# A change to a kernel

A Trainium2 kernel in raw Bass for eight cores. Each change is traced through the code before it is run; then its result is given, and at the end why.

## The inputs

From the reference program:

~~~python
D_MODEL = 1024
BATCH = 1
SEQ = 2048
DEPTH = 1
N_MIXERS = 2
ATTN_HEADS = 16
ATTN_KV_HEADS = 2
ATTN_HEAD_DIM = 64
WINDOW = 128
BLOCK = 128
ATTN_QKV_WIDTH = (ATTN_HEADS + 2 * ATTN_KV_HEADS) * ATTN_HEAD_DIM
MLSTM_HEADS = 8
MLSTM_QK_DIM = 64
MLSTM_V_DIM = 128
CHUNK = 64
MLSTM_IN_WIDTH = MLSTM_HEADS * (2 * MLSTM_QK_DIM + 2 * MLSTM_V_DIM) + 2 * MLSTM_HEADS
D_FF = 2816
CONV_WIDTH = 3
PLE_DIM = 256
LN_EPS = 1e-5
ALPHA = (2.0 * DEPTH) ** 0.25
BETA = (8.0 * DEPTH) ** -0.25
kernel_name = "hybrid_swa_sink_mlstm_convffn_deepnorm"
N_ATTN_LAYERS = _n_layers_of(0)
N_MLSTM_LAYERS = _n_layers_of(1)
_drawn_inputs = setup_inputs
def setup_inputs(seed: int = 0) -> dict:
    key = jax.random.key(seed)
    ks = jax.random.split(key, 24)
    nrm = lambda k, shape: jax.random.normal(k, shape, jnp.float32)
    NA, NM = N_ATTN_LAYERS, N_MLSTM_LAYERS
    f_bias = jnp.broadcast_to(jnp.linspace(3.0, 6.0, MLSTM_HEADS, dtype=jnp.float32), (NM, MLSTM_HEADS))
    mlstm_b_gates = jnp.concatenate(
        [0.1 * nrm(ks[8], (NM, MLSTM_HEADS)), f_bias + 0.1 * nrm(ks[9], (NM, MLSTM_HEADS))], axis=-1)
    return {
        "x": nrm(ks[0], (BATCH, SEQ, D_MODEL)),
        "p": nrm(ks[1], (DEPTH, BATCH, SEQ, PLE_DIM)),
        "attn_w_qkv": nrm(ks[2], (NA, D_MODEL, ATTN_QKV_WIDTH)) * D_MODEL ** -0.5,
        "attn_b_qkv": 0.02 * nrm(ks[3], (NA, ATTN_QKV_WIDTH)),
        "attn_sinks": 0.5 * nrm(ks[4], (NA, ATTN_HEADS)),
        "attn_w_o": nrm(ks[5], (NA, ATTN_HEADS * ATTN_HEAD_DIM, D_MODEL)) * (ATTN_HEADS * ATTN_HEAD_DIM) ** -0.5 * BETA,
        "mlstm_w_in": nrm(ks[6], (NM, D_MODEL, MLSTM_IN_WIDTH)) * D_MODEL ** -0.5,
        "mlstm_b_gates": mlstm_b_gates,
        "mlstm_w_out": nrm(ks[7], (NM, MLSTM_HEADS * MLSTM_V_DIM, D_MODEL)) * (MLSTM_HEADS * MLSTM_V_DIM) ** -0.5 * BETA,
        "ln1_g": 1.0 + 0.02 * nrm(ks[10], (DEPTH, D_MODEL)),
        "ln1_b": 0.02 * nrm(ks[11], (DEPTH, D_MODEL)),
        "ffn_w_up": nrm(ks[12], (DEPTH, D_MODEL, 2 * D_FF)) * D_MODEL ** -0.5,
        "ffn_conv_w": nrm(ks[13], (DEPTH, CONV_WIDTH, 2 * D_FF)) * CONV_WIDTH ** -0.5,
        "ffn_conv_b": 0.02 * nrm(ks[14], (DEPTH, 2 * D_FF)),
        "ffn_w_down": nrm(ks[15], (DEPTH, D_FF, D_MODEL)) * D_FF ** -0.5 * BETA,
        "ple_w": nrm(ks[16], (DEPTH, PLE_DIM, D_MODEL)) * PLE_DIM ** -0.5,
        "ple_gate_w": nrm(ks[17], (DEPTH, D_MODEL, D_MODEL)) * D_MODEL ** -0.5,
        "ple_gate_b": 0.02 * nrm(ks[18], (DEPTH, D_MODEL)),
        "ln2_g": 1.0 + 0.02 * nrm(ks[19], (DEPTH, D_MODEL)),
        "ln2_b": 0.02 * nrm(ks[20], (DEPTH, D_MODEL)),
    }
def setup_inputs(seed=0):
    import zlib
    import numpy as np
    out = dict(_drawn_inputs(seed))
    spreads = {}
    factors = {'attn_b_qkv': 5.879,
     'attn_sinks': 5.822,
     'ln1_g': 2.987,
     'ln1_b': 2.894,
     'ffn_conv_b': 6.984,
     'ple_gate_b': 64.0,
     'ln2_g': 8.07,
     'ln2_b': 8.379}
    for name, (base, spread) in spreads.items():
        noise = np.random.default_rng([zlib.crc32(name.encode()), seed]).standard_normal(out[name].shape)
        drawn = base * np.exp(spread * noise) if base else spread * noise
        out[name] = __import__('jax').numpy.asarray(drawn.astype(out[name].dtype))
    for name, factor in factors.items():
        out[name] = (out[name] * factor).astype(out[name].dtype)
    return out
~~~

## The kernel

This version passes the check below. Parts that the changes do not touch are left out, as marked.

~~~python
from contextlib import ExitStack
import numpy as np
import concourse.bass as bass
from concourse import mybir
F32 = mybir.dt.float32
F32R = mybir.dt.float32r
ALU = mybir.AluOpType
ACT = mybir.ActivationFunctionType
P = 128
CORES = 8
SEQ, D = 2048, 1024
HEADS, KV, HD = 16, 2, 64
PAIRS = HEADS // KV
FF, PLE = 2816, 256
WINDOW, CONV = 128, 3
KT = D // P
NF = FF // P
HALF = 512
TOK = SEQ // CORES
TB = TOK // P
HALO = CONV - 1
NQ = HALO + TOK
NK = WINDOW + NQ
HK = HALO + P
HR = HALO * PAIRS
# ... lines 26 to 30 left out
ORDER = ([("k", 0), ("q", 0), ("v", 0)] + [("q", j) for j in range(1, PAIRS)] + [("p", 0)]
# ... lines 32 to 34 left out
UNIT = {name: u for u, name in enumerate(ORDER)}
EARLY = 3
RAW = 6
SPLIT = 6
# ... lines 39 to 45 left out
C_BK = C_BQ + PAIRS
C_BV = C_BK + 1
C_END = C_BV + 1
# ... lines 49 to 51 left out
T_END = T_REAL + 1
H_DIST = 0
# ... lines 54 to 56 left out
H_END = H_SINK + KV
Z_PARTS = [(0, 4), (4, 6), (6, 7), (7, 8)]
ZN_PARTS = [(0, 1), (1, 4), (4, 7), (7, 8)]
# ... lines 60 to 65 left out
def build(nc, xT, pT_in, w_qkv, w_o, w_ple, w_gate, w_up, w_down, columns, tables, halo_tables, sinks,
# ... lines 67 to 70 left out
    with ExitStack() as ctx:
# ... lines 72 to 81 left out
        def new(name, shape, dt=F32):
            return nc.alloc_sbuf_tensor_at(name, shape, dt, offset=room(size(shape)))
        def share(*tensors):
            place = room(max(sum(size(s) for _, s, _ in ts) for ts in tensors))
            made = []
            for ts in tensors:
                o = place
                for name, shape, dt in ts:
                    made.append(nc.alloc_sbuf_tensor_at(name, shape, dt, offset=o))
                    o += size(shape)
            return made
        raw = [new(f"raw{i}", [P, 1024]) for i in range(RAW)]
        split = [[new(f"w{i}{part}", [P, 1024], F32R) for part in ("h", "l")] for i in range(SPLIT)]
        x_raw = new("x_raw", [P, KT, NK])
        xh, xl, x1h, x1l = share([("xh", [P, KT, NK], F32R), ("xl", [P, KT, NK], F32R)],
                                 [("x1h", [P, KT, NQ], F32R), ("x1l", [P, KT, NQ], F32R)])
        qh, ql, g2_b, b2_b, gelu0, gelu1, acth0, acth1, acth2, acth3, actl0, actl1, actl2, actl3, tap0, tap1 = share(
            [("qh", [P, PAIRS, NQ], F32R), ("ql", [P, PAIRS, NQ], F32R)],
            [("g2_b", [P, D], F32), ("b2_b", [P, D], F32)] + [(f"gelu{i}", [P, TOK], F32) for i in range(2)]
            + [(f"act{part}{i}", [P, TOK], F32R) for part in "hl" for i in range(ACTS)]
# ... lines 102 to 108 stand in the diff
        gelu, tap = (gelu0, gelu1), (tap0, tap1)
        ks = [new(f"k{part}", [P, NK], F32R) for part in ("h", "l")]
# ... lines 111 to 117 stand in the diff
        g1_b, b1_b, gate_bb = new("g1_b", [P, D]), new("b1_b", [P, D]), new("gate_bb", [P, D])
        cols, table = new("cols", [P, C_END]), new("table", [P, T_END])
        hal = new("hal", [P, H_END])
# ... lines 121 to 127 stand in the diff
        hsink, hm, hbias, hsmx, hesink, hden, hrden = (
            new(n, [P, KV]) for n in ("hsink", "hm", "hbias", "hsmx", "hesink", "hden", "hrden"))
        hmean, hvar = new("hmean", [P, HALO]), new("hvar", [P, HALO])
        hz, hsq = new("hz", [P, KT, HALO]), new("hsq", [P, KT, HALO])
        mhalf = new("mhalf", [P, HALO])
        stats, mv = new("stats", [P, TB, KT, 6]), new("mv", [P, TB, 2])
        rstd, shift = new("rstd", [P, TB, 1]), new("shift", [P, TB, 1])
        bank = [ctx.enter_context(nc.psum_tensor(f"bank{i}", [P, HALF], F32)) for i in range(8)]
        def sem(name):
            return ctx.enter_context(nc.semaphore(name))
        raw_in = [sem(f"raw_in{i}") for i in range(RAW)]
        early_in = [[sem(f"early_in{u}{i}") for i in range(2)] for u in range(EARLY)]
        early_hi, early_lo = sem("early_hi"), [sem("early_lo0"), sem("early_lo1")]
        x_in = [sem(f"x_in{i}") for i in range(KT)]
        cols_in, table_in, sinks_in, hal_in, p_in = (sem("cols_in"), sem("table_in"), sem("sinks_in"), sem("hal_in"),
                                                 sem("p_in"))
        rows1_in, rows2_in = sem("rows1_in"), sem("rows2_in")
        w_hi, w_lo_gp, w_lo_ve, w_used = sem("w_hi"), sem("w_lo_gp"), sem("w_lo_ve"), sem("w_used")
        const_ok, ident_ok, ones_ok = sem("const_ok"), sem("ident_ok"), sem("ones_ok")
        x_hi, x_lo, p_hi, p_lo = sem("x_hi"), sem("x_lo"), sem("p_hi"), sem("p_lo")
# ... lines 148 to 156 stand in the diff
        ple_ps, ple_ok = sem("ple_ps"), sem("ple_ok")
        z_ok, z_turned, z_read, ln1_ok, zn_ve, zn_act = sem("z_ok"), sem("z_turned"), sem("z_read"), sem("ln1_ok"), sem("zn_ve"), \
            sem("zn_act")
        x1_turned, x1_sum, x1_hi, x1_lo = sem("x1_turned"), sem("x1_sum"), sem("x1_hi"), sem("x1_lo")
        ln1_var, ln1_rstd, ln2_var, ln2_rstd, hz_var, hz_rstd = (sem("ln1_var"), sem("ln1_rstd"), sem("ln2_var"),
                                                                 sem("ln2_rstd"), sem("hz_var"), sem("hz_rstd"))
        hz_ps, hz_mean, hz_sq, hz_sum, hz_hi, hz_lo = (sem("hz_ps"), sem("hz_mean"), sem("hz_sq"), sem("hz_sum"), sem("hz_hi"),
                                                        sem("hz_lo"))
        gate_ps, gate_sum, gate_sig, resid, rows1_ok = (sem("gate_ps"), sem("gate_sum"), sem("gate_sig"), sem("resid"),
                                                        sem("rows1_ok"))
# ... lines 167 to 174 stand in the diff
            end = end or n + 1
            if n == KT - 1:
                return bank[B_O[0]][:, b * P:(b + 1) * P]
            return bank[rows_bank(b, n // 4)][:, n % 4 * P:(n % 4 + end - n) * P]
        def q_bank(j):
            return bank[B_Q[(j + 1) % 2]]
# ... lines 181 to 184 left out
        def low_done(u):
            return (w_lo_ve, lows_before(u + 1, True)) if low_on_vector(u) else (w_lo_gp, lows_before(u + 1, False))
        def blocks(w):
            return w[:, :].rearrange("p (k m) -> p k m", k=KT)
        def f32(ap):
            return ap.bitcast(F32)
        block = ctx.enter_context(nc.Block())
        @block.sync
        def _(sp):
            def load(u):
# ... lines 195 to 198 left out
                elif u >= RAW:
                    sp.wait_ge(*low_done(u - RAW))
                sp.dma_start(raw[u % RAW][:, :], weights[kind](i)).then_inc(raw_in[u % RAW], 16)
            def load_early(u, i):
                kind, n = ORDER[u]
                sp.dma_start(raw[u][:, i * HALF:(i + 1) * HALF],
                             weights[kind](n)[:, i * HALF:(i + 1) * HALF]).then_inc(early_in[u][i], 16)
# ... lines 206 to 231 left out
            for b, half, done, count in ((0, 1, y_ve, 1), (0, 0, y_gp, 1), (1, 0, y_ve, 2), (1, 1, y_ve, 3)):
                sp.wait_ge(done, count)
                sp.dma_start(out[b, :, half * HALF:(half + 1) * HALF],
                             y[:, b, half * HALF:(half + 1) * HALF]).then_inc(stored, 16)
            sp.wait_ge(stored, 16 * 2 * TB)
        @block.tensor
        def _(pe):
            def mm3(o, a, b, start, stop):
                pe.matmul(o, a[0], b[0], start=start, stop=False, skip_group_check=True)
                pe.matmul(o, a[0], b[1], start=False, stop=False, skip_group_check=True)
                return pe.matmul(o, a[1], b[0], start=False, stop=stop, skip_group_check=True)
            def stationary(u, o, x, x_ready=None):
                if u >= EARLY:
                    pe.wait_ge(*low_done(u))
                w = split[u % SPLIT]
                for k in range(KT):
                    if u < EARLY and k % (KT // 2) == 0:
                        pe.wait_ge(early_lo[k * 2 // KT], u + 1)
                    if x_ready == x_lo:
                        pe.wait_ge(x_lo, k + 1)
                    if x_ready == o_lo and k == PAIRS - 1:
                        pe.wait_ge(o_lo, PAIRS)
                    last = mm3(o, [blocks(w[i])[:, k, :] for i in range(2)], [x[i](k) for i in range(2)],
                               k == 0, k == KT - 1)
# ... lines 256 to 267 stand in the diff
                if j >= 1:
                    pe.wait_ge(logits_ok, TB * j)
                for b in range(TB):
                    for n, (a, e) in enumerate(((0, 0), (0, 1), (1, 0))):
                        for h in range(KV):
                            last = pe.matmul(bank[B_QK[h]][:, b * 2 * P:(b + 1) * 2 * P],
                                             qs[a][h * HD:(h + 1) * HD, j, HALO + b * P:HALO + (b + 1) * P],
                                             ks[e][h * HD:(h + 1) * HD, HALO + b * P:HALO + (b + 2) * P],
                                             start=n == 0, stop=n == 2, skip_group_check=True)
                last.then_inc(qk_ps, 1)
            def turn_v():
# ... lines 279 to 286 stand in the diff
                    if j >= 1:
                        pe.wait_ge(probT_ok[b], j)
                    for kt in range(2):
                        for h in range(KV):
                            last = pe.transpose(bank[B_PT[b]][:, (2 * kt + h) * P:(2 * kt + h + 1) * P],
                                                prob[:, b, h, kt * P:(kt + 1) * P], ident[:, :])
# ... lines 293 to 320 stand in the diff
                last.then_inc(h_qk, 1)
# ... lines 322 to 355 stand in the diff
            def keep_warm(n):
                for _ in range(n):
                    pe.matmul(bank[B_O[1]][:, 0:P], ones[:, :], ones[:, :], start=True, stop=True, skip_group_check=True)
            def project_o(n):
# ... lines 360 to 365 stand in the diff
            def turn_z(n):
                pe.wait_ge(z_ok, n + 1)
                if n == Z_PARTS[1][1]:
                    pe.wait_ge(z_read, 2)
                for b in range(TB):
# ... lines 371 to 375 left out
            def turn_x1(k):
                if k == 1:
                    pe.wait_ge(ple_ok, 2 * TB - 1)
# ... lines 379 to 385 left out
            def halo_mean(src):
                pe.matmul(bank[B_HALO][:, 0:KT * HALO], ones[:, :], src, start=True, stop=True,
                          skip_group_check=True).then_inc(hz_ps, 1)
            def gates(k):
                u = UNIT["g", k]
                pe.wait_ge(*low_done(u))
# ... lines 392 to 412 left out
            def down(f):
                pe.wait_ge(*low_done(UNIT["d", f]))
# ... lines 415 to 420 left out
                last.then_inc(w_used, 1)
            def down_last():
                def wait_for(f):
                    pe.wait_ge(*low_done(UNIT["d", f]))
# ... lines 425 to 431 left out
                for half in range(2):
                    for f in range(NF - LATE, NF):
                        last = down_part(f, 1, half)
                    last.then_inc(down_ps, 1)
# ... lines 436 to 468 stand in the diff
                    turn_z(n - 1)
            embed(1, 0, 0)
            turn_z(KT - 1)
            embed(1, 0, 1)
# ... lines 473 to 477 left out
            for k in range(KT):
# ... lines 479 to 481 left out
                if k == 0:
                    pe.wait_ge(ple_ok, 2 * TB)
# ... lines 484 to 495 left out
        def _(sc):
            def copy(o, i):
                return sc.activation(o, i, ACT.Copy)
            def high(kind, i):
                u = UNIT[kind, i]
                sc.wait_ge(raw_in[u % RAW], 16 * (u // RAW + (u % RAW >= EARLY)))
                if u >= SPLIT:
                    sc.wait_ge(w_used, u - SPLIT + 1)
                copy(split[u % SPLIT][0][:, :], raw[u % RAW][:, :]).then_inc(w_hi, 1)
            def x_high(k):
                sc.wait_ge(x_in[k], 16)
                copy(xh[:, k, :], x_raw[:, k, :]).then_inc(x_hi, 1)
            def q_high(j):
                sc.wait_ge(q_sum, j + 1)
                copy(qh[:, j, :], q_bank(j)[:, 0:NQ]).then_inc(q_hi, 1)
            def exps(j):
                for b in range(TB):
                    sc.wait_ge(logits_ok, j * TB + b + 1)
                    for h in range(KV):
# ... lines 515 to 523 stand in the diff
                    sc.activation(hprob[0:HR, h, :], hprob[0:HR, h, :], ACT.Exp, scale=hal[0:HR, H_SLOPE + h:H_SLOPE + h + 1],
                                  bias=hbias[0:HR, h:h + 1], accum_out=hden[0:HR, h:h + 1])
                sc.activation(hesink[0:HR, :], hsmx[0:HR, :], ACT.Exp).then_inc(h_exp, 1)
            def prob_out(j):
# ... lines 528 to 543 stand in the diff
                copy(split[u][0][:, s], raw[u][:, s]).then_inc(early_hi, 1)
            sc.wait_ge(ones_ok, 1)
            sc.activation(hesink[0:HR, :], ones[0:HR, 0:KV], ACT.Exp)
            for k in range(KT):
# ... lines 548 to 551 left out
            high_early(1, 1)
            sc.wait_ge(k_sum, 1)
            copy(ks[0][:, :], bank[B_Q[0]][:, 0:NK]).then_inc(k_hi, 1)
            high_early(2, 0)
# ... lines 556 to 593 stand in the diff
            for k in range(3):
                high("g", k)
            for b in range(TB):
                ple_out(1, b)
            sc.wait_ge(ln1_ok, 1)
            def normalise_z(part):
                n, end = ZN_PARTS[part]
                if part == len(ZN_PARTS) - 1:
                    sc.wait_ge(zn_ve, part + 1)
                sc.activation(zn[:, 1, n * P:end * P], z_rows(1, n, end), ACT.Identity, scale=rstd[:, 1, :],
                              bias=shift[:, 1, :]).then_inc(zn_act, 1)
            normalise_z(0)
            normalise_z(1)
            for k in range(KT):
                sc.wait_ge(x1_sum, k + 1)
                copy(x1h[:, k, HALO:NQ], bank[B_X1[k % 2]][:, 0:TOK]).then_inc(x1_hi, 1)
# ... lines 610 to 613 left out
                if k == KT - 2:
                    sc.wait_ge(hz_sum, 1)
                    copy(x1h[:, :, 0:HALO], hz[:, :, :]).then_inc(hz_hi, 1)
# ... lines 617 to 625 left out
            def new_tap(kind, a, f, free, done):
# ... lines 627 to 630 left out
                sc.activation(tap[a][:, :], up_bank(kind, f)[:, HALO:NQ], ACT.Identity, scale=cols[:, c + 2:c + 3],
                              bias=cols[:, c + 3:c + 4]).then_inc(done, 1)
# ... lines 633 to 652 left out
            sc.activation(y[:, 0, 0:HALF], bank[rows_bank(0, 0)][:, :], ACT.Identity, scale=rstd[:, 0, :],
                          bias=shift[:, 0, :]).then_inc(y_act, 1)
        @block.vector
        def _(ve):
            def own():
                ve.drain()
            def low(kind, i):
# ... lines 660 to 662 left out
                ve.tensor_tensor(w[1][:, :], raw[u % RAW][:, :], f32(w[0][:, :]), ALU.subtract).then_inc(w_lo_ve, 1)
            def low_early(u, i):
                s = slice(i * HALF, (i + 1) * HALF)
                ve.wait_ge(early_hi, 2 * u + i + 1)
                ve.tensor_tensor(split[u][1][:, s], raw[u][:, s], f32(split[u][0][:, s]), ALU.subtract).then_inc(early_lo[i], 1)
            def add_q(j):
                ve.wait_ge(*used("q", j))
                ve.tensor_scalar(q_bank(j)[:, 0:NQ], q_bank(j)[:, 0:NQ], table[:, T_QS + j:T_QS + j + 1],
                                 bqs[:, j:j + 1], ALU.mult, ALU.add).then_inc(q_sum, 1)
            def low_q(j):
                ve.wait_ge(q_hi, j + 1)
                ve.tensor_tensor(ql[:, j, :], q_bank(j)[:, 0:NQ], f32(qh[:, j, :]), ALU.subtract).then_inc(q_lo, 1)
            def logits(j):
                ve.wait_ge(qk_ps, j + 1)
                if j >= 1:
                    ve.wait_ge(prob_turned, TB * j)
                for b in range(TB):
                    for h in range(KV):
                        last = ve.tensor_tensor_reduce(prob[:, b, h, :], bank[B_QK[h]][:, b * 2 * P:(b + 1) * 2 * P],
                                                       table[:, T_DIST + b * 2 * P:T_DIST + (b + 1) * 2 * P],
# ... lines 683 to 714 stand in the diff
                ve.tensor_tensor(xl[:, k, :], x_raw[:, k, :], f32(xh[:, k, :]), ALU.subtract).then_inc(x_lo, 1)
                if k == 0:
                    low_early(0, 0)
            low_early(1, 0)
            ve.wait_ge(cols_in, 16)
            ve.wait_ge(*used("k", 0))
            ve.tensor_scalar(bank[B_Q[0]][:, 0:NK], bank[B_Q[0]][:, 0:NK], cols[:, C_BK:C_BK + 1], None,
                             ALU.add).then_inc(k_sum, 1)
# ... lines 723 to 725 left out
            ve.tensor_tensor(ks[1][:, :], bank[B_Q[0]][:, 0:NK], f32(ks[0][:, :]), ALU.subtract).then_inc(k_lo, 1)
# ... lines 727 to 729 left out
            low_q(0)
            ve.wait_ge(sinks_in, 16)
            ve.wait_ge(hal_in, 16)
            ve.tensor_scalar(nsink_b[:, :, :], sink_b[:, :, :], -1.0, None, ALU.mult)
# ... lines 734 to 791 stand in the diff
                for b in range(TB):
                    for n in range(first, end):
                        last = ln_stats(b, n, z_rows(b, n))
                return last
# ... lines 796 to 799 left out
            for n in range(KT):
                if n in (KT - 2, KT - 1):
                    first, end = Z_PARTS[n - KT + 2]
                    ve.wait_ge(z_turned, end)
                    ln1_stats(first, end).then_inc(z_read, 1)
                ve.wait_ge(*used("o", n))
                ve.scalar_tensor_tensor(x_raw[:, n, NK - NQ:NK], x_raw[:, n, NK - NQ:NK], ALPHA, bank[B_O[n % 2]][:, 0:NQ],
                                        ALU.mult, ALU.add).then_inc(z_ok, 1)
                if n % 2 == 0 and n + 3 < KT:
                    low("o", n + 3)
                if n == 1:
                    ve.wait_ge(rows1_in, 16 * 3)
                    ve.tensor_scalar(g1_b[:, :], g1_b[:, :], ALPHA, None, ALU.mult)
                    ve.tensor_scalar(b1_b[:, :], b1_b[:, :], ALPHA, None, ALU.mult).then_inc(rows1_ok, 1)
                if n == 5:
                    low("g", 1)
            for n, end in Z_PARTS[2:]:
                ve.wait_ge(z_turned, end)
# ... lines 818 to 825 left out
            def normalise_z(part):
                n, end = ZN_PARTS[part]
# ... lines 828 to 940 left out
        def _(gp):
            gp.memset(ones[:, :], 1.0 / D).then_inc(ones_ok, 1)
            gp.memset(ident[:, :], 0.0).then_inc(const_ok, 1)
# ... lines 944 to 946 left out
            last.then_inc(hq_zero, 1)
# ... lines 948 to 950 left out
            def lows(first, end):
                for u in range(first, end):
                    if not low_on_vector(u):
                        w = split[u % SPLIT]
                        gp.wait_ge(w_hi, u + 1 - EARLY)
                        gp.tensor_tensor(w[1][:, :], raw[u % RAW][:, :], f32(w[0][:, :]), ALU.subtract).then_inc(w_lo_gp, 1)
            def inverse_deviation(o, var):
                gp.tensor_scalar(o, var, EPS, None, ALU.add)
                gp.drain()
                return gp.tensor_tensor(o, o, mhalf[:, 0:o.shape[-1]], ALU.pow)
            for u in range(EARLY):
                gp.wait_ge(early_hi, 2 * u + 2)
# ... lines 963 to 971 stand in the diff
                return ap.unsqueeze(2).to_broadcast([P, KT, HALO])
            def per_token(ap):
                return ap.unsqueeze(1).to_broadcast([P, KT, HALO])
            lows(UNIT["g", 3], UNIT["g", 5])
# ... lines 976 to 978 left out
            gp.tensor_tensor(hsq[:, :, :], hz[:, :, :], hz[:, :, :], ALU.mult).then_inc(hz_sq, 1)
# ... lines 980 to 989 left out
            gp.tensor_scalar(hz[:, :, :], hz[:, :, :], table[:, T_REAL:T_REAL + 1], None, ALU.mult).then_inc(hz_sum, 1)
            gp.wait_ge(rows1_ok, 1)
            lows(UNIT["ug", 0], UNIT["ug", 2])
            for b in range(TB):
# ... lines 994 to 997 left out
                gp.tensor_tensor(y[:, b, :], y[:, b, :], b1_b[:, :], ALU.add).then_inc(resid, 1)
# ... lines 999 to 1009 left out
def halo_and_tokens(a, core, before):
    first = core * TOK - before
# ... lines 1012 to 1051 left out
        bq.transpose(0, 2, 1).reshape(P, PAIRS), bkv.T], axis=1)
# ... lines 1053 to 1065 left out
    for core in range(CORES):
# ... lines 1067 to 1079 left out
~~~

## The check

Each version is built for the chip and then run in the instruction-level simulator with its race detector on. The run must end, and the outputs must be finite and agree with the reference within bounds. A version can fail by a data race, a semaphore race, a deadlock, NaN or inf, wrong values, a read of memory that it has not written, or a refusal by the build. The simulator fills memory that was never written with NaN and refuses most reads of bytes that still belong to an earlier tile.

## Change 1, to the kernel above

~~~diff
--- before.py
+++ after.py
@@ -102,7 +102,7 @@
             + [(f"tap{i}", [P, TOK], F32) for i in range(2)])
         oh, ol, zn, gate = share([("oh", [P, PAIRS, NQ], F32R), ("ol", [P, PAIRS, NQ], F32R)],
                                  [("zn", [P, TB, D], F32), ("gate", [P, TB, D], F32)])
-        prob, probT, y = share([("prob", [P, TB, KV, 2 * P], F32), ("probT", [P, TB, 2, KV, P], F32)],
+        prob, probT, y = share([("prob", [P, TB, KV, 2 * P], F32), ("probT", [P, 2 * TB, KV, P], F32)],
                                [("y", [P, TB, D], F32)])
         xs, x1s, qs, os_ = (xh, xl), (x1h, x1l), (qh, ql), (oh, ol)
         acts = ((acth0, actl0), (acth1, actl1), (acth2, actl2), (acth3, actl3))
@@ -111,7 +111,6 @@
         v_tmp = new("v_tmp", [P, NK])
         v = new("v", [P, TB + 1, P])
         v_first = new("v_first", [P, P])
-        o_tok = new("o_tok", [P, TB, KV * HD])
         ple = new("ple", [P, TB, D])
         p_raw = new("p_raw", [P, 2, TOK])
         ps_ = [new(f"p{part}", [P, 2, TOK], F32R) for part in ("h", "l")]
@@ -121,7 +120,9 @@
         ident, ones = new("ident", [P, P]), new("ones", [P, P])
         sink_b, nsink_b = new("sink_b", [P, KV, PAIRS]), new("nsink_b", [P, KV, PAIRS])
         bqs = new("bqs", [P, PAIRS])
-        negm, smx, esink, den, rden = (new(n, [P, 2, TB, KV]) for n in ("negm", "smx", "esink", "den", "rden"))
+        negm, esink, den = (new(n, [P, 2, TB, KV]) for n in ("negm", "esink", "den"))
+        rden = new("rden", [P, 2, TB, KV, HD])
+        rdenT = new("rdenT", [P, TOK])
         hprob, hprobT, hprobT_first = new("hprob", [P, KV, HK]), new("hprobT", [P, KV, HR]), new("hprobT_first", [P, KV, HR])
         hqs = [new(f"hq{part}", [P, P], F32R) for part in ("h", "l")]
         ho = new("ho", [P, KV * HD])
@@ -148,9 +149,10 @@
         k_sum, k_hi, k_lo = sem("k_sum"), sem("k_hi"), sem("k_lo")
         v_sum, v_turned, v_ok = sem("v_sum"), sem("v_turned"), sem("v_ok")
         q_sum, q_hi, q_lo = sem("q_sum"), sem("q_hi"), sem("q_lo")
-        qk_ps, logits_ok, sink_arg, exps_ok = sem("qk_ps"), sem("logits_ok"), sem("sink_arg"), sem("exps_ok")
+        qk_ps, logits_ok, exps_ok, rden_ok = sem("qk_ps"), sem("logits_ok"), sem("exps_ok"), sem("rden_ok")
         esink_ok, prob_turned, probT_ok = sem("esink_ok"), sem("prob_turned"), [sem("probT_ok0"), sem("probT_ok1")]
-        pv_ps, o_ok, o_turned, o_hi, o_lo = sem("pv_ps"), sem("o_ok"), sem("o_turned"), sem("o_hi"), sem("o_lo")
+        pv_ps, rden_turned, rdenT_ok, o_ok, o_hi, o_lo = (sem("pv_ps"), sem("rden_turned"), sem("rdenT_ok"), sem("o_ok"),
+                                                          sem("o_hi"), sem("o_lo"))
         hq_zero, hq_ok = sem("hq_zero"), sem("hq_ok")
         h_qk, h_max, h_exp, h_turned, h_probT = sem("h_qk"), sem("h_max"), sem("h_exp"), sem("h_turned"), sem("h_probT")
         h_pv, h_o, h_oT, h_hi, h_lo = sem("h_pv"), sem("h_o"), sem("h_oT"), sem("h_hi"), sem("h_lo")
@@ -167,8 +169,9 @@
         tapg_ok, tapu_ok, convg_ok, gelu_ok = sem("tapg_ok"), sem("tapu_ok"), sem("convg_ok"), sem("gelu_ok")
         prod_ok, act_hi, act_lo, down_ps = sem("prod_ok"), sem("act_hi"), sem("act_lo"), sem("down_ps")
         ln2_ok, y_act, y_ve, y_gp, stored = sem("ln2_ok"), sem("y_act"), sem("y_ve"), sem("y_gp"), sem("stored")
-        B_Q, B_QK, B_PT, B_PV, B_OT = (0, 1), (2, 3), (4, 5), 6, 7
-        B_O, B_X1, B_PLE, B_HALO = (0, 1), (1, 2), (2, 3), 3
+        B_Q, B_QK, B_PT, B_PV, B_V, B_VT = (0, 1), (2, 3), (4, 5), (6, 7), 6, 7
+        B_H, B_HS = 0, (0, 6)
+        B_O, B_X1, B_PLE, B_HALO = (0, 1), (1, 2), ((1, 1), (2, 3)), 3
         def rows_bank(b, half):
             return 4 + 2 * half + b
         def z_rows(b, n, end=None):
@@ -256,12 +259,22 @@
                 last.then_inc(w_used, 1)
             def tokens(x, first, n):
                 return [lambda k, i=i: x[i][:, k, first:first + n] for i in range(2)]
-            def project_q(j):
-                if j == 1:
-                    pe.wait_ge(k_lo, 1)
-                if j >= 2:
-                    pe.wait_ge(q_lo, j - 1)
-                stationary(UNIT["q", j], q_bank(j)[:, 0:NQ], tokens(xs, NK - NQ, NQ))
+            def project_q(j, first, end):
+                if first == 0:
+                    if j == 1:
+                        pe.wait_ge(k_lo, 1)
+                    if j >= 2:
+                        pe.wait_ge(q_lo, j - 1)
+                    if j >= 1:
+                        pe.wait_ge(*low_done(UNIT["q", j]))
+                if j == 0:
+                    return stationary(UNIT["q", 0], q_bank(0)[:, 0:NQ], tokens(xs, NK - NQ, NQ))
+                x, w = tokens(xs, NK - NQ, NQ), split[UNIT["q", j] % SPLIT]
+                for k in range(first, end):
+                    last = mm3(q_bank(j)[:, 0:NQ], [blocks(w[i])[:, k, :] for i in range(2)], [x[i](k) for i in range(2)],
+                               k == 0, k == KT - 1)
+                if end == KT:
+                    last.then_inc(w_used, 1)
             def scores(j):
                 pe.wait_ge(q_lo, j + 1)
                 pe.wait_ge(k_lo, 1)
@@ -279,8 +292,8 @@
                 pe.wait_ge(v_sum, 1)
                 pe.wait_ge(ident_ok, 1)
                 for i in range(TB + 1):
-                    pe.transpose(bank[B_OT][:, i * P:(i + 1) * P], v_tmp[:, HALO + i * P:HALO + (i + 1) * P], ident[:, :])
-                pe.transpose(bank[B_OT][0:HALO, HALF - P:HALF], v_tmp[:, 0:HALO], ident[:, :]).then_inc(v_turned, 1)
+                    pe.transpose(bank[B_VT][:, i * P:(i + 1) * P], v_tmp[:, HALO + i * P:HALO + (i + 1) * P], ident[:, :])
+                pe.transpose(bank[B_VT][0:HALO, HALF - P:HALF], v_tmp[:, 0:HALO], ident[:, :]).then_inc(v_turned, 1)
             def turn_prob(j):
                 for b in range(TB):
                     pe.wait_ge(exps_ok, j * TB + b + 1)
@@ -293,28 +306,29 @@
                     last.then_inc(prob_turned, 1)
             def weigh_v(j):
                 pe.wait_ge(v_ok, 1)
-                if j >= 1:
-                    pe.wait_ge(o_ok, j)
+                pe.wait_ge(rdenT_ok, j + 1)
                 for b in range(TB):
                     pe.wait_ge(probT_ok[b], j + 1)
+                for t, first, end in ((1, 0, TOK), (0, 0, P), (2, P, TOK)):
+                    slots = slice(1, 3) if t == 1 else slice(t * 3 // 2, t * 3 // 2 + 1)
                     for h in range(KV):
-                        for kt in range(2):
-                            last = pe.matmul(bank[B_PV][:, (b * KV + h) * HD:(b * KV + h + 1) * HD],
-                                             probT[:, b, kt, h, :], v[:, b + kt, h * HD:(h + 1) * HD],
-                                             start=kt == 0, stop=kt == 1, skip_group_check=True)
+                        last = pe.matmul(bank[B_PV[j % 2]][h * HD:(h + 1) * HD, first:end], v[:, t, h * HD:(h + 1) * HD],
+                                         probT[:, slots, h, :], start=t == 1, stop=t == 2, skip_group_check=True)
                 last.then_inc(pv_ps, 1)
-            def turn_o(j):
-                pe.wait_ge(o_ok, j + 1)
-                if j >= 1:
-                    pe.wait_ge(o_lo, j)
+            def turn_rden(j):
+                pe.wait_ge(rden_ok, j + 1)
+                if j >= 2:
+                    pe.wait_ge(o_lo, j - 1)
                 for b in range(TB):
-                    last = pe.transpose(bank[B_OT][:, b * P:(b + 1) * P], o_tok[:, b, :], ident[:, :])
-                last.then_inc(o_turned, 1)
+                    last = pe.transpose(bank[B_PV[j % 2]][:, TOK + b * P:TOK + (b + 1) * P],
+                                        rden[:, j % 2, b].rearrange("p h d -> p (h d)"), ident[:, :])
+                last.then_inc(rden_turned, 1)
             def halo_scores():
                 pe.wait_ge(hq_ok, 1)
+                pe.wait_ge(o_lo, PAIRS - 3)
                 for n, (a, e) in enumerate(((0, 0), (0, 1), (1, 0))):
                     for h in range(KV):
-                        last = pe.matmul(bank[B_Q[h]][:, 0:HK],
+                        last = pe.matmul(bank[B_HS[h]][:, 0:HK],
                                          hqs[a][h * HD:(h + 1) * HD, :],
                                          ks[e][h * HD:(h + 1) * HD, 0:HK],
                                          start=n == 0, stop=n == 2, skip_group_check=True)
@@ -322,34 +336,32 @@
             def halo_turn_prob():
                 pe.wait_ge(h_exp, 1)
                 for h in range(KV):
-                    pe.transpose(bank[B_Q[0]][:, h * HR:(h + 1) * HR], hprob[0:HR, h, HALO:HK], ident[0:HR, 0:HR])
+                    pe.transpose(bank[B_H][:, h * HR:(h + 1) * HR], hprob[0:HR, h, HALO:HK], ident[0:HR, 0:HR])
                 for h in range(KV):
-                    last = pe.transpose(bank[B_Q[0]][0:HALO, (KV + h) * HR:(KV + h + 1) * HR], hprob[0:HR, h, 0:HALO],
+                    last = pe.transpose(bank[B_H][0:HALO, (KV + h) * HR:(KV + h + 1) * HR], hprob[0:HR, h, 0:HALO],
                                         ident[0:HR, 0:HR])
                 last.then_inc(h_turned, 1)
             def halo_weigh_v():
                 pe.wait_ge(h_probT, 1)
                 for h in range(KV):
                     s = slice(h * HD, (h + 1) * HD)
-                    pe.matmul(bank[B_Q[1]][0:HR, s], hprobT[:, h, :], v[:, 0, s], start=True, stop=False,
+                    pe.matmul(bank[B_H][0:HR, TOK + h * HD:TOK + (h + 1) * HD], hprobT[:, h, :], v[:, 0, s], start=True, stop=False,
                               skip_group_check=True)
-                    last = pe.matmul(bank[B_Q[1]][0:HR, s], hprobT_first[0:HALO, h, :], v_first[0:HALO, s],
+                    last = pe.matmul(bank[B_H][0:HR, TOK + h * HD:TOK + (h + 1) * HD], hprobT_first[0:HALO, h, :], v_first[0:HALO, s],
                                      start=False, stop=True, skip_group_check=True)
                 last.then_inc(h_pv, 1)
             def halo_turn_o():
                 pe.wait_ge(h_o, 1)
-                pe.transpose(bank[B_Q[0]][:, 0:HR], ho[0:HR, :], ident[0:HR, 0:HR]).then_inc(h_oT, 1)
+                pe.transpose(bank[B_H][:, 0:HR], ho[0:HR, :], ident[0:HR, 0:HR]).then_inc(h_oT, 1)
             def embed(i, b, k):
                 u = UNIT["p", i]
                 if (b, k) == (0, 0):
                     pe.wait_ge(*low_done(u))
                     pe.wait_ge(p_lo, 1)
-                if k == 0 and i == 0:
-                    pe.wait_ge(logits_ok, TB * PAIRS)
-                elif k == 0:
-                    pe.wait_ge(ple_ok, b + 1)
+                if k == 0 and (i, b) != (0, 0):
+                    pe.wait_ge(ple_ok, 1 if i == 0 else 2)
                 w = split[u % SPLIT]
-                last = mm3(bank[B_PLE[b]][:, :], [ps_[e][:, k, b * P:(b + 1) * P] for e in range(2)],
+                last = mm3(bank[B_PLE[i][b]][:, :], [ps_[e][:, k, b * P:(b + 1) * P] for e in range(2)],
                            [w[e][:, k * HALF:(k + 1) * HALF] for e in range(2)], k == 0, k == 1)
                 if k == 1:
                     last.then_inc(w_used if b == TB - 1 else ple_ps, 1)
@@ -360,6 +372,8 @@
                 if n == 0:
                     pe.wait_ge(h_lo, 1)
                     pe.wait_ge(o_lo, PAIRS - 1)
+                if n == 1:
+                    pe.wait_ge(ple_ok, TB)
                 if n >= 2:
                     pe.wait_ge(z_ok, n - 1)
                 stationary(UNIT["o", n], bank[B_O[n % 2]][:, 0:NQ], tokens(os_, 0, NQ), o_lo)
@@ -436,33 +450,37 @@
             pe.wait_ge(ones_ok, 1)
             keep_warm(WARM_START)
             stationary(UNIT["k", 0], bank[B_Q[0]][:, 0:NK], tokens(xs, 0, NK), x_lo)
-            project_q(0)
-            stationary(UNIT["v", 0], bank[B_PV][:, 0:NK], tokens(xs, 0, NK))
+            project_q(0, 0, KT)
+            stationary(UNIT["v", 0], bank[B_V][:, 0:NK], tokens(xs, 0, NK))
+            project_q(1, 0, KT // 2)
             for j in range(PAIRS - 1):
                 scores(j)
                 if j == 0:
                     turn_v()
-                if j >= 2:
-                    turn_o(j - 2)
-                project_q(j + 1)
+                if j >= 1:
+                    turn_rden(j - 1)
+                project_q(j + 1, KT // 2, KT)
                 if j >= 1:
                     weigh_v(j - 1)
+                if j + 2 < PAIRS:
+                    project_q(j + 2, 0, KT // 2)
+                else:
+                    for k in range(2):
+                        embed(0, 0, k)
+                    halo_scores()
                 turn_prob(j)
             scores(PAIRS - 1)
-            halo_scores()
-            turn_o(PAIRS - 3)
+            embed(0, 1, 0)
+            pe.wait_ge(h_max, 1)
+            turn_rden(PAIRS - 2)
+            halo_turn_prob()
             weigh_v(PAIRS - 2)
-            for k in range(2):
-                embed(0, 0, k)
+            halo_weigh_v()
             turn_prob(PAIRS - 1)
-            halo_turn_prob()
-            turn_o(PAIRS - 2)
-            halo_weigh_v()
+            halo_turn_o()
+            turn_rden(PAIRS - 1)
+            embed(0, 1, 1)
             weigh_v(PAIRS - 1)
-            halo_turn_o()
-            for k in range(2):
-                embed(0, 1, k)
-            turn_o(PAIRS - 1)
             for n in range(KT):
                 project_o(n)
                 if n >= 1:
@@ -515,9 +533,16 @@
                         last = sc.activation(prob[:, b, h, :], prob[:, b, h, :], ACT.Exp, scale=-1.0,
                                              bias=negm[:, j % 2, b, h:h + 1], accum_out=den[:, j % 2, b, h:h + 1])
                     last.then_inc(exps_ok, 1)
+            def rden_out(j):
+                sc.wait_ge(rden_turned, j + 1)
+                if j >= 1:
+                    sc.wait_ge(o_ok, j)
+                copy(rdenT[:, :], bank[B_PV[j % 2]][:, TOK:2 * TOK]).then_inc(rdenT_ok, 1)
             def exp_sink(j):
-                sc.wait_ge(sink_arg, j + 1)
-                sc.activation(esink[:, j % 2], smx[:, j % 2], ACT.Exp).then_inc(esink_ok, 1)
+                for h in range(KV):
+                    last = sc.activation(esink[:, j % 2, :, h:h + 1], negm[:, j % 2, :, h:h + 1], ACT.Exp,
+                                         bias=sink_b[:, h, j:j + 1])
+                last.then_inc(esink_ok, 1)
             def halo_exps():
                 sc.wait_ge(h_max, 1)
                 for h in range(KV):
@@ -528,16 +553,16 @@
                 sc.wait_ge(prob_turned, j * TB + 1)
                 if j >= 1:
                     sc.wait_ge(pv_ps, j)
-                copy(probT[:, 0].rearrange("p a h q -> p (a h q)"), bank[B_PT[0]][:, :]).then_inc(probT_ok[0], 1)
+                copy(probT[:, 0:2].rearrange("p a h q -> p (a h q)"), bank[B_PT[0]][:, :]).then_inc(probT_ok[0], 1)
             def o_high(j):
-                sc.wait_ge(o_turned, j + 1)
-                copy(oh[:, j, HALO:NQ], bank[B_OT][:, 0:TOK]).then_inc(o_hi, 1)
+                sc.wait_ge(o_ok, j + 1)
+                copy(oh[:, j, HALO:NQ], bank[B_PV[j % 2]][:, 0:TOK]).then_inc(o_hi, 1)
             def ple_out(i, b):
                 if b == 0:
                     sc.wait_ge(ple_ps, i + 1)
                 else:
                     sc.wait_ge(*used("p", i))
-                copy(ple[:, b, i * HALF:(i + 1) * HALF], bank[B_PLE[b]][:, :]).then_inc(ple_ok, 1)
+                copy(ple[:, b, i * HALF:(i + 1) * HALF], bank[B_PLE[i][b]][:, :]).then_inc(ple_ok, 1)
             def high_early(u, i):
                 sc.wait_ge(early_in[u][i], 16)
                 s = slice(i * HALF, (i + 1) * HALF)
@@ -556,38 +581,41 @@
             high_early(2, 1)
             q_high(0)
             high("q", 1)
+            high("q", 2)
+            sc.wait_ge(v_turned, 1)
+            copy(v[:, :, :].rearrange("p t d -> p (t d)"), bank[B_VT][:, 0:HALF - P])
+            copy(v_first[0:HALO, :], bank[B_VT][0:HALO, HALF - P:HALF]).then_inc(v_ok, 1)
             for j in range(PAIRS):
                 if j >= 1:
                     prob_out(j - 1)
-                if j + 2 < PAIRS:
-                    high("q", j + 2)
-                elif j + 2 == PAIRS:
+                if j >= 2:
+                    o_high(j - 2)
+                if j >= 1:
+                    rden_out(j - 1)
+                if j == PAIRS - 1:
+                    halo_exps()
+                exps(j)
+                if j + 1 < PAIRS:
+                    q_high(j + 1)
+                exp_sink(j)
+                if j + 3 < PAIRS:
+                    high("q", j + 3)
+                elif j + 3 == PAIRS:
                     high("p", 0)
                 else:
-                    high("o", 0)
-                    high("o", 1)
-                if j == 0:
-                    sc.wait_ge(v_turned, 1)
-                    copy(v[:, :, :].rearrange("p t d -> p (t d)"), bank[B_OT][:, 0:HALF - P])
-                    copy(v_first[0:HALO, :], bank[B_OT][0:HALO, HALF - P:HALF]).then_inc(v_ok, 1)
+                    high("o", j + 2 - PAIRS)
                 if j == 1:
                     sc.wait_ge(p_in, 16)
                     copy(ps_[0][:, :, :], p_raw[:, :, :]).then_inc(p_hi, 1)
-                exps(j)
-                if j >= 2:
-                    o_high(j - 2)
-                if j == PAIRS - 1:
-                    halo_exps()
-                exp_sink(j)
-                if j + 1 < PAIRS:
-                    q_high(j + 1)
+                if j == PAIRS - 2:
+                    ple_out(0, 0)
             prob_out(PAIRS - 1)
             o_high(PAIRS - 2)
+            rden_out(PAIRS - 1)
             sc.wait_ge(h_oT, 1)
-            copy(oh[:, :, 0:HALO], bank[B_Q[0]][:, 0:HR].rearrange("p (t j) -> p j t", t=HALO)).then_inc(h_hi, 1)
+            copy(oh[:, :, 0:HALO], bank[B_H][:, 0:HR].rearrange("p (t j) -> p j t", t=HALO)).then_inc(h_hi, 1)
             o_high(PAIRS - 1)
-            for b in range(TB):
-                ple_out(0, b)
+            ple_out(0, 1)
             for n in range(2, KT):
                 high("o", n)
             high("p", 1)
@@ -683,32 +711,24 @@
                                                        -SLOPES[h * PAIRS + j], nsink_b[:, h, j:j + 1],
                                                        ALU.add, ALU.min, negm[:, j % 2, b, h:h + 1])
                     last.then_inc(logits_ok, 1)
-                own()
-                ve.tensor_tensor(smx[:, j % 2], negm[:, j % 2],
-                                 sink_b[:, :, j].unsqueeze(1).to_broadcast([P, TB, KV]), ALU.add).then_inc(sink_arg, 1)
             def inverse(j):
                 ve.wait_ge(exps_ok, TB * (j + 1))
                 ve.wait_ge(esink_ok, j + 1)
                 ve.tensor_tensor(den[:, j % 2], den[:, j % 2], esink[:, j % 2], ALU.add)
                 own()
-                ve.reciprocal(rden[:, j % 2], den[:, j % 2])
-                own()
+                ve.reciprocal(rden[:, j % 2], den[:, j % 2].unsqueeze(3).to_broadcast([P, TB, KV, HD])).then_inc(rden_ok, 1)
             def prob_out(j):
                 ve.wait_ge(prob_turned, j * TB + 2)
                 if j >= 1:
                     ve.wait_ge(pv_ps, j)
-                ve.tensor_copy(probT[:, 1].rearrange("p a h q -> p (a h q)"), bank[B_PT[1]][:, :]).then_inc(probT_ok[1], 1)
-            def normalise(j):
+                ve.tensor_copy(probT[:, 2:4].rearrange("p a h q -> p (a h q)"), bank[B_PT[1]][:, :]).then_inc(probT_ok[1], 1)
+            def divide_o(j):
+                pv = bank[B_PV[j % 2]]
                 ve.wait_ge(pv_ps, j + 1)
-                if j >= 1:
-                    ve.wait_ge(o_turned, j)
-                ve.tensor_tensor(o_tok[:, :, :].rearrange("p b (h d) -> p (b h) d", h=KV),
-                                 bank[B_PV][:, 0:TB * KV * HD].rearrange("p (c d) -> p c d", d=HD),
-                                 rden[:, j % 2].rearrange("p b h -> p (b h)").unsqueeze(2).to_broadcast([P, TB * KV, HD]),
-                                 ALU.mult).then_inc(o_ok, 1)
+                ve.tensor_tensor(pv[:, 0:TOK], pv[:, 0:TOK], rdenT[:, :], ALU.mult).then_inc(o_ok, 1)
             def low_o(j):
                 ve.wait_ge(o_hi, j + 1)
-                ve.tensor_tensor(ol[:, j, HALO:NQ], bank[B_OT][:, 0:TOK], f32(oh[:, j, HALO:NQ]),
+                ve.tensor_tensor(ol[:, j, HALO:NQ], bank[B_PV[j % 2]][:, 0:TOK], f32(oh[:, j, HALO:NQ]),
                                  ALU.subtract).then_inc(o_lo, 1)
             for k in range(KT):
                 ve.wait_ge(x_hi, k + 1)
@@ -734,58 +754,58 @@
             ve.tensor_tensor(hsink[0:HR, :], hal[0:HR, H_SINK:H_SINK + KV], hal[0:HR, H_INV:H_INV + KV], ALU.mult)
             own()
             ve.wait_ge(*used("v", 0))
-            ve.tensor_scalar(v_tmp[:, :], bank[B_PV][:, 0:NK], cols[:, C_BV:C_BV + 1], None, ALU.add).then_inc(v_sum, 1)
+            ve.tensor_scalar(v_tmp[:, :], bank[B_V][:, 0:NK], cols[:, C_BV:C_BV + 1], None, ALU.add).then_inc(v_sum, 1)
             for j in range(PAIRS):
                 if j >= 1:
                     prob_out(j - 1)
                 logits(j)
                 if j + 1 < PAIRS:
                     add_q(j + 1)
+                if j >= 2:
+                    low_o(j - 2)
+                if j + 1 < PAIRS:
+                    low_q(j + 1)
+                if j == PAIRS - 2:
+                    ve.wait_ge(hq_zero, 1)
+                    own()
+                    for i in range(2):
+                        last = ve.tensor_copy(hqs[i][:, 0:HR].rearrange("d (t j) -> d j t", t=HALO), f32(qs[i][:, :, 0:HALO]))
+                    last.then_inc(hq_ok, 1)
                 if j == PAIRS - 1:
+                    ve.wait_ge(h_turned, 1)
+                    ve.tensor_copy(hprobT[:, :, :].rearrange("p h r -> p (h r)"), bank[B_H][:, 0:KV * HR])
+                    ve.tensor_copy(hprobT_first[0:HALO, :, :].rearrange("p h r -> p (h r)"),
+                                   bank[B_H][0:HALO, KV * HR:2 * KV * HR]).then_inc(h_probT, 1)
+                inverse(j)
+                if j >= 1:
+                    divide_o(j - 1)
+                if j == PAIRS - 2:
                     ve.wait_ge(h_qk, 1)
                     for h in range(KV):
-                        ve.tensor_tensor_reduce(hprob[0:HR, h, :], bank[B_Q[h]][0:HR, 0:HK], hal[0:HR, H_DIST:H_DIST + HK],
+                        ve.tensor_tensor_reduce(hprob[0:HR, h, :], bank[B_HS[h]][0:HR, 0:HK], hal[0:HR, H_DIST:H_DIST + HK],
                                                 1.0, hsink[0:HR, h:h + 1], ALU.add, ALU.max, hm[0:HR, h:h + 1])
                     own()
                     ve.scalar_tensor_tensor(hbias[0:HR, :], hm[0:HR, :], -1.0, hal[0:HR, H_SLOPE:H_SLOPE + KV],
                                             ALU.mult, ALU.mult)
                     own()
                     ve.tensor_tensor(hsmx[0:HR, :], hal[0:HR, H_SINK:H_SINK + KV], hbias[0:HR, :], ALU.add).then_inc(h_max, 1)
-                if j >= 2:
-                    low_o(j - 2)
-                if j >= 1:
-                    inverse(j - 1)
-                if j + 1 < PAIRS:
-                    low_q(j + 1)
-                if j + 1 == PAIRS - 1:
-                    ve.wait_ge(hq_zero, 1)
-                    own()
-                    for i in range(2):
-                        last = ve.tensor_copy(hqs[i][:, 0:HR].rearrange("d (t j) -> d j t", t=HALO), f32(qs[i][:, :, 0:HALO]))
-                    last.then_inc(hq_ok, 1)
-                if j >= 1:
-                    normalise(j - 1)
-            ve.wait_ge(h_turned, 1)
-            ve.tensor_copy(hprobT[:, :, :].rearrange("p h r -> p (h r)"), bank[B_Q[0]][:, 0:KV * HR])
-            ve.tensor_copy(hprobT_first[0:HALO, :, :].rearrange("p h r -> p (h r)"),
-                           bank[B_Q[0]][0:HALO, KV * HR:2 * KV * HR]).then_inc(h_probT, 1)
-            prob_out(PAIRS - 1)
-            low_o(PAIRS - 2)
             ve.wait_ge(h_exp, 1)
             ve.tensor_tensor(hden[0:HR, :], hden[0:HR, :], hesink[0:HR, :], ALU.add)
             own()
             ve.reciprocal(hrden[0:HR, :], hden[0:HR, :])
-            inverse(PAIRS - 1)
+            own()
             ve.wait_ge(h_pv, 1)
             ve.tensor_tensor(ho[0:HR, :].rearrange("r (h d) -> r h d", h=KV),
-                             bank[B_Q[1]][0:HR, 0:KV * HD].rearrange("r (h d) -> r h d", h=KV),
+                             bank[B_H][0:HR, TOK:TOK + KV * HD].rearrange("r (h d) -> r h d", h=KV),
                              hrden[0:HR, :].unsqueeze(2).to_broadcast([HR, KV, HD]), ALU.mult).then_inc(h_o, 1)
-            normalise(PAIRS - 1)
+            prob_out(PAIRS - 1)
+            low_o(PAIRS - 2)
             ve.wait_ge(h_hi, 1)
-            ve.tensor_tensor(ol[:, :, 0:HALO], bank[B_Q[0]][:, 0:HR].rearrange("p (t j) -> p j t", t=HALO),
+            ve.tensor_tensor(ol[:, :, 0:HALO], bank[B_H][:, 0:HR].rearrange("p (t j) -> p j t", t=HALO),
                              f32(oh[:, :, 0:HALO]), ALU.subtract).then_inc(h_lo, 1)
+            divide_o(PAIRS - 1)
+            low_o(PAIRS - 1)
             low("o", 1)
-            low_o(PAIRS - 1)
             def ln_stats(b, part, src):
                 return ve.bn_stats(stats[:, b, part, :], src)
             def ln1_stats(first, end):
@@ -963,9 +983,14 @@
                 gp.tensor_tensor(split[u][1][:, HALF:], raw[u][:, HALF:], f32(split[u][0][:, HALF:]),
                                  ALU.subtract).then_inc(early_lo[1], 1)
             lows(EARLY, UNIT["q", 3])
-            gp.wait_ge(p_hi, 1)
-            gp.tensor_tensor(ps_[1][:, :, :], p_raw[:, :, :], f32(ps_[0][:, :, :]), ALU.subtract).then_inc(p_lo, 1)
-            lows(UNIT["q", 3], UNIT["g", 3])
+            for j in range(PAIRS - 2):
+                gp.wait_ge(rden_ok, j + 1)
+                lows(UNIT["q", 3] + j, UNIT["q", 4] + j)
+                if j == 1:
+                    gp.wait_ge(p_hi, 1)
+                    gp.tensor_tensor(ps_[1][:, :, :], p_raw[:, :, :], f32(ps_[0][:, :, :]), ALU.subtract).then_inc(p_lo, 1)
+            gp.wait_ge(h_max, 1)
+            lows(UNIT["o", 0], UNIT["g", 3])
             gp.wait_ge(ln1_var, 1)
             inverse_deviation(rstd[:, :, 0], mv[:, :, 1]).then_inc(ln1_rstd, 1)
             def per_block(ap):
~~~

### Trace

1. The diff, in order:
- `probT` becomes [P, 2*TB, KV, P]. `o_tok` and `smx` go, `rden` grows to [P,2,TB,KV,HD], `rdenT` [P,256] is new.
- `sink_arg` and `o_turned` go; `rden_ok`, `rden_turned`, `rdenT_ok` come.
- Banks: PV (6,7), V 6, VT 7, halo 0 with scores in (0,6), PLE ((1,1),(2,3)).
- `project_q` is split into halves. `weigh_v` writes head dim by tokens, `turn_rden` replaces `turn_o`, and the halo stages and `embed` move.
- ScalarE: `rden_out`, `exp_sink` from `negm` with bias, v copies before the loop, `high` one unit further ahead.
- VectorE: `inverse` broadcasts, `divide_o` is in place in PSUM, halo work moves.
- GpSimd: weight lows paced by `rden_ok` and `h_max`.

2. Space and names. `o_tok` frees 1024 B and `rdenT` takes 1024. `rden` goes from 32 to 2048 B and `smx` frees 32, so growth is about 2 KiB. Large tensors (raw 24576, split 49152, x 12352+24704, shares 20480+16512+8192, ple 8192, p 6144, rows 12288, v and k about 6.7K, tables and rest about 11.6K) come near 201 KB, against about 213 KB usable on trn2 by the Trainium skill's SBUF page. One more semaphore net is small. No printed line still names `o_tok`, `smx`, `o_turned` or `B_OT`.

3. Do the `probT` slots match the values? `prob_out` fills slots 0:2 for b=0 and 2:4 for b=1, so slot = 2b+kt, and the value tile is b+kt. t=1 takes slots 1,2 (b0 kt1, b1 kt0), output 0:256. t=0 gives 0*3//2=0, output 0:128. t=2 gives 6//2=3, output 128:256. Out is [64, 256] or [64, 128], and the moving counts agree. Right pairing.

4. Accumulation flags. In bank PV[j%2], h=0 writes partitions 0:64 and h=1 writes 64:128, disjoint quadrants. Each opens with start at t=1 over all 256 columns; t=0 and t=2 add with start False. The Trainium skill's PSUM page has a start clear the written quadrants over the whole bank, bits and not data. The reciprocal columns 256:512 keep their data, and ScalarE has copied them by `rdenT_ok`. The q group is left open between halves: q(j+2) sits in one bank while scores use 2,3, turns use 4,5 and PV uses 6,7. Nothing else starts there.

5. Layout and arithmetic. `rden` transposed gives partition h*64+d, column token, the same as the PV output; multiplication gives what `turn_o` produced. `exp_sink`: exp(negm + sink) with `sink_b[:, h, j:j+1]` as bias equals the former `smx` sum. `sink_b` has landed, since VectorE waits `sinks_in` before any `logits_ok`, and `exps(j)` precedes on ScalarE.

6. Buffer reuse by parity. `negm[j%2]` is rewritten by `logits(j+2)`; `inverse(j)` waited `esink_ok` j+1, so `exp_sink(j)` has finished. `den[j%2]` and `esink[j%2]` are rewritten after `logits_ok` of j+2, an increment behind `inverse(j)` on VectorE's strict FIFO. `rden[j%2]` is rewritten by `inverse(j+2)`, after `divide_o(j)` waited `pv_ps` j+1; `weigh_v(j)` waited `rdenT_ok`, itself after `rden_turned`. `rdenT`: `rden_out(j)` waits `o_ok` j. VectorE's read of `rdenT` has no direct wait, but `pv_ps` carries it.

7. PV banks. `turn_rden(j)` for j>=2 waits `o_lo` j-1, meaning `low_o(j-2)` is done in the same bank. j=0 uses bank 6, read earlier for `v_tmp`; `rden_ok` 1 follows that. j=1 uses bank 7; `rden_ok` 2 needs `exps(1)`, behind ScalarE's v copies. Engines take turns: transpose, ScalarE copy, matmul, VectorE multiply, ScalarE high, VectorE low, each by a semaphore. No two meet in the bank.

8. First trips for deadlock. PE: `project_q(1,0,4)` waits `k_lo`, then scores(0), then `turn_v`. ScalarE waits `v_turned` before its loop; its q_high(0) came earlier, VectorE gives `q_lo` 1 and `v_sum`, and PE reaches `turn_v`. Then `project_q(1,4,8)`, and `project_q(2,0,4)` needs `q_lo` 1 and unit 4 low, which `high("q",2)` before the loop feeds. For q3, PE trip 1 needs GpSimd after `rden_ok` 1, from `inverse(0)` in VectorE's trip 0, and high q3 in ScalarE's trip 0. Clear.

9. Middle trip j=5. ScalarE: prob_out(4), o_high(3) on `o_ok` 4, rden_out(4) on `rden_turned` 5. PE gives that after scores(5) with `rden_ok` 5 from VectorE trip 4, and `o_lo` 3. Then weigh_v(4) gives `pv_ps` 5, which VectorE wants only at the end of trip 5. `project_q(7,0,4)` needs q7 low, released by `rden_ok` 5, and `q_lo` 6. Unit order for `w_hi` is q1,q2 then q(j+3), p0 at trip 5, o0, o1. `w_used` order k,q0,v,q1..q7,p0,o is kept, so `used` counts hold.

10. Trip j=6. Does `embed(0,0,*)` overwrite q(6) in bank 1? scores(6) waited `q_lo` 7, so bank 1 is free. `halo_scores` waits `hq_ok`, which follows `low_q(7)`, freeing bank 0, and `o_lo` 5, freeing bank 6 after PV(4). VectorE waits `h_qk` after divide_o(5), whose `pv_ps` 6 PE gave before. ScalarE's `ple_out(0,0)` wants `ple_ps` 1, issued before `halo_scores`. No cycle.

11. Tail. embed(0,1,0) waits `ple_ok` 1, then `h_max` guards bank 6 before turn_rden(6). ScalarE trip 7: rden_out(6), halo_exps, exps(7). PE halo_turn_prob gets `h_exp`; VectorE trip 7 issues logits(7) before its `h_turned` wait. halo_weigh_v uses bank 0 columns 256:384 after `h_probT`. VectorE order ho, prob_out(7), low_o(6) matches PE's turn_prob(7), halo_turn_o, turn_rden(7) on `o_lo` 6. `h_hi` comes behind rden_out(7), `o_ok` 7 is present. weigh_v(7) then divide_o(7), `o_ok` 8. embed(0,1,1) closes bank 1's group, and project_o(1) waits `ple_ok` 2; project_o(0) waits `h_lo`.

12. VectorE's own drains. The one after `logits` went, and its reader `smx` went too. `hrden` gets one before its use, the sum before `reciprocal` has one. The den read goes through a stride-0 broadcast of one tensor, and `divide_o` takes one PSUM input. Legal by the printed rules.

13. One unseen part: the loads of `g2_b` and `b2_b` over `qh`/`ql` stand in lines left out, and `h_qk` now comes before scores(7). Which semaphore guards them is not shown, so no finding rests on it.

14. Weighing: every printed chain closes. The riskiest new access is `halo_scores` writing bank 6 between PV(4) and PV(6), closed by `pe.wait_ge(o_lo, PAIRS - 3)` before and `pe.wait_ge(h_max, 1)` after. The forecast is a pass, with the unseen load guard as the remaining doubt.

Verdict before the run: it passes the check (chance of passing: 84 in 100).

### Result

The version passed the check. It also gave the right result on a Trainium2 chip.

## Why change 1 passed

A near version failed with a data race:

~~~text
PsumBankConflict: PSUM bank conflict (core 0): PE WRITE(bank6) and the earlier DVE READ(bank6) both use PSUM bank 6, partitions 0-31, and nothing orders them: the earlier instruction is DVE instruction #125 and engine PE is only synchronized with DVE instructions through #121.
[cut]
~~~

From that version to this one:

~~~diff
--- before.py
+++ after.py
@@ -471,6 +471,7 @@
                 turn_prob(j)
             scores(PAIRS - 1)
+            embed(0, 1, 0)
+            pe.wait_ge(h_max, 1)
             turn_rden(PAIRS - 2)
-            embed(0, 1, 0)
             halo_turn_prob()
             weigh_v(PAIRS - 2)
~~~

The easiest place to break is bank 6 between the halo scores and `turn_rden(6)`. `B_HS = 0, (0, 6)` puts the halo scores of h=1 in bank 6, and VectorE reads them in `ve.tensor_tensor_reduce(hprob[0:HR, h, :], bank[B_HS[h]][0:HR, 0:HK], ...)`. That read stands in trip 6 after `inverse(6)`, which gives `rden_ok` 7, and after `divide_o(5)`. `turn_rden(6)` writes columns 256:512 of the same bank but waits only for `rden_ok` 7 and `o_lo` 5, and both counts come before the halo read.

The near version lacked `pe.wait_ge(h_max, 1)`. Its message has PE writing bank 6 over a DVE read at partitions 0-31, with PE synchronized only through #121 while the read is #125. The message names no source line, but the printed code leaves one pair: the h=1 reduce over 16 rows is VectorE's only read of bank 6 between `low_o(4)`, which `o_lo` 5 covers, and the multiply of `divide_o(6)`, which comes after `turn_rden(6)`, and `turn_rden(6)` is PE's only write of bank 6 between the halo scores and the `h_exp` wait. Which instruction #121 is cannot be counted from the printed lines; the last VectorE increment that `turn_rden(6)` waits for is that of the reciprocal in `inverse(6)`.

`h_max` is raised after both reduces, so the added wait orders the write. Moving `embed(0, 1, 0)` ahead adds no such order: it writes bank 1 and waits for ScalarE's `ple_ok` 1. The deciding rule is the Trainium skill's in "PSUM — Partial Sum Buffer": accesses by two engines are guarded by bank and quadrant, so disjoint columns do not help. The message enforces the same rule.

The trace in hindsight. The forecast was right. Steps 11 and 14 decided it: `h_max` guards bank 6 before `turn_rden(6)`, with `o_lo` 5 guarding the earlier side in step 10. Step 7 alone leaves the halo read out of bank 6's account; step 11 supplies it. The space total in step 2 estimates tables whose widths are left out, and step 13 rests on unprinted loads of `g2_b` and `b2_b`. The pass settles both doubts for the build and the simulated run, while the lines themselves remain unprinted; the correct chip result is separate evidence.

To carry over. When a change lends a PSUM bank to a side computation inside a pipelined loop, check that the bank's next writer waits for a count raised after the side computation's last read, because an earlier count from the same reading engine does not cover it, even for disjoint columns.
